# A change to a kernel

A Trainium2 kernel in Tile. Each change is traced through the code before it is run; then its result is given, and at the end why.

## The inputs

From the reference program:

~~~python
D_MODEL = 1024
BATCH = 1
SEQ = 512
DEPTH = 2
CHUNK = 64
N_MIXERS = 4
N_A = len(range(0, DEPTH, N_MIXERS))
N_B = len(range(1, DEPTH, N_MIXERS))
N_C = len(range(2, DEPTH, N_MIXERS))
N_D = len(range(3, DEPTH, N_MIXERS))
EPS = 1e-6
Q_BLOCK = 128
MLA_HEADS = 16
MLA_NOPE = 64
MLA_ROPE = 32
MLA_QK = MLA_NOPE + MLA_ROPE
MLA_V = 64
MLA_Q_RANK = 384
MLA_KV_RANK = 256
ROPE_BASE = 10000.0
ML_HEADS = 4
ML_QK = D_MODEL // 8
ML_V = D_MODEL // 4
GATE_CAP = 15.0
GLA_HEADS = 4
GLA_K = D_MODEL // 8
GLA_V = D_MODEL // 4
GLA_GATE_RANK = 16
GLA_TAU = 16.0
CONV_WIDTH = 31
D_FF = 4 * D_MODEL
kernel_name = 'hybrid_streaming_encoder_block'
~~~

The reference program's inputs, by name, type and shape:

~~~text
x: float32 [1, 512, 1024]
norm_mix: float32 [2, 1024]
norm_ffn: float32 [2, 1024]
mla_w_dq: float32 [1, 1024, 384]
mla_q_norm: float32 [1, 384]
mla_w_uq: float32 [1, 384, 1536]
mla_w_dkv: float32 [1, 1024, 288]
mla_kv_norm: float32 [1, 256]
mla_w_ukv: float32 [1, 256, 2048]
mla_q_gain: float32 [1, 96]
mla_k_gain: float32 [1, 96]
mla_w_o: float32 [1, 1024, 1024]
mlstm_w_in: float32 [1, 1024, 3072]
mlstm_w_if: float32 [1, 1024, 8]
mlstm_b_if: float32 [1, 8]
mlstm_head_norm: float32 [1, 1024]
mlstm_w_o: float32 [1, 1024, 1024]
gla_w_in: float32 [0, 1024, 3072]
gla_w_a1: float32 [0, 1024, 16]
gla_w_a2: float32 [0, 16, 512]
gla_b_a: float32 [0, 512]
gla_head_norm: float32 [0, 1024]
gla_w_o: float32 [0, 1024, 1024]
conv_w_pw1: float32 [0, 1024, 2048]
conv_b_pw1: float32 [0, 2048]
conv_w_dw: float32 [0, 31, 1024]
conv_b_dw: float32 [0, 1024]
conv_ln_g: float32 [0, 1024]
conv_ln_b: float32 [0, 1024]
conv_w_pw2: float32 [0, 1024, 1024]
conv_b_pw2: float32 [0, 1024]
ffn_w1: float32 [2, 1024, 4096]
ffn_w2: float32 [2, 4096, 1024]
~~~

## The kernel

This version passes the check below.

~~~python
import math
from contextlib import ExitStack
import numpy as np
import concourse.bass as bass
import concourse.tile as tile
from concourse import mybir
from concourse._compat import with_exitstack
F32 = mybir.dt.float32
F32R = mybir.dt.float32r
AF = mybir.ActivationFunctionType
ALU = mybir.AluOpType
AX = mybir.AxisListType
P = 128
T = 512
NB = T // P
D = 1024
KD = D // P
DFF = 4096
EPS = 1e-6
H = 16
NOPE = 64
ROPE = 32
QK = 96
VD = 64
QR = 384
KVR = 256
NP_ = H // 2
PAIR_W = 3 * 2 * QK + 2 * 2 * (NOPE + VD)
MH = 4
DK = 128
DV = 256
CAP = 15.0
WMAX = 1088
C_ID = 0
C_U = C_ID + P
C_L = C_U + P
C_MB = C_L + P
C_GQ = C_MB + P
C_GK = C_GQ + QK
C_BIF = C_GK + QK
C_NM = C_BIF + 2 * MH
C_NF = C_NM + 2 * KD
C_QN = C_NF + 2 * KD
C_KN = C_QN + 3
C_HN = C_KN + 2
C_END = C_HN + 8
@with_exitstack
def trunk(ctx: ExitStack, tc, a, yT, dbg=None):
    nc = tc.nc
    mult, add, sub, amax, amin, apow = ALU.mult, ALU.add, ALU.subtract, ALU.max, ALU.min, ALU.pow
    cp = ctx.enter_context(tc.tile_pool(name="cp", bufs=1))
    wp = ctx.enter_context(tc.tile_pool(name="wp", bufs=3))
    up = ctx.enter_context(tc.tile_pool(name="up", bufs=2))
    sp = ctx.enter_context(tc.tile_pool(name="sp", bufs=4))
    pp = ctx.enter_context(tc.tile_pool(name="pp", bufs=2, space=bass.MemoryType.PSUM))
    uid = [0]
    def nm(s):
        uid[0] += 1
        return f"{s}_{uid[0]}"
    def ps_mm():
        return pp.tile([P, 512], F32, tag="mm", bufs=3, name=nm("mm"))
    def ps_tp():
        return pp.tile([P, 512], F32, tag="tp", bufs=4, name=nm("tp"))
    def tmp(dt=F32):
        return up.tile([P, 512], dt, tag="t", bufs=8, name=nm("t"))
    def small(n=16):
        return sp.tile([P, 16], F32, tag="sm", bufs=24, name=nm("sm"))[:, :n]
    def big(dt):
        return up.tile([P, 4, 512], dt, tag="big", bufs=6, name=nm("big"))
    cst = cp.tile([P, C_END], F32, name="cst")
    def xtile():
        return up.tile([P, T], F32, tag="x", bufs=KD, name=nm("x"))
    def load_x():
        for m in range(KD):
            xs[m] = xtile()
            nc.sync.dma_start(xs[m], a["xT"][m])
    xs = {}
    nc.sync.dma_start(cst, a["const"])
    load_x()
    ident = cst[:, C_ID:C_ID + P]
    umask = cst[:, C_U:C_U + P]
    lmask = cst[:, C_L:C_L + P]
    mbig = cst[:, C_MB:C_MB + P]
    ones = cp.tile([P, P], F32, name="ones")
    nc.gpsimd.memset(ones, 1.0)
    nhalf = cp.tile([P, 16], F32, name="nhalf")
    nc.gpsimd.memset(nhalf, -0.5)
    phalf = cp.tile([P, 16], F32, name="phalf")
    nc.gpsimd.memset(phalf, 0.5)
    amask = cp.tile([P, T], F32, name="amask")
    nc.gpsimd.memset(amask, 0.0)
    nc.gpsimd.memset(amask[0:64, T - 64:T], -1e30)
    def load_w(src, n):
        raw = wp.tile([P, WMAX], F32, tag="wr", name=nm("wr"))
        nc.sync.dma_start(raw[:, :n], src)
        hi = wp.tile([P, WMAX], F32R, tag="wh", name=nm("wh"))
        lo = wp.tile([P, WMAX], F32R, tag="wl", name=nm("wl"))
        nc.scalar.copy(hi[:, :n], raw[:, :n])
        nc.vector.tensor_sub(lo[:, :n], raw[:, :n], hi[:, :n].bitcast(F32))
        return hi, lo
    def mm3(out, lh, ll, rh, rl, start, stop):
        nc.tensor.matmul(out, lhsT=lh, rhs=rh, start=start, stop=False)
        nc.tensor.matmul(out, lhsT=lh, rhs=rl, start=False, stop=False)
        nc.tensor.matmul(out, lhsT=ll, rhs=rh, start=False, stop=stop)
    def proj(out, w, off, stride, m, rhs):
        n = len(rhs)
        hi, lo = w
        for k in range(n):
            c = slice(off + k * stride, off + k * stride + m)
            mm3(out, hi[:, c], lo[:, c], rhs[k][0], rhs[k][1], k == 0, k == n - 1)
    def col_stat(sq, scale_ap, dim, with_root=False):
        ps = ps_tp()
        for t in range(NB):
            nc.tensor.matmul(ps[:, 2 * t:2 * t + 2], lhsT=sq[:, t * P:(t + 1) * P], rhs=ones[:, 0:2],
                             start=True, stop=True)
        return ps[:, 0:2 * NB].rearrange("p (t two) -> p t two", two=2)[:, :, 0]
    def rows(r):
        dg = tmp()
        for t in range(NB):
            nc.vector.tensor_scalar_mul(dg[:, t * P:(t + 1) * P], ident, r[:, t:t + 1])
        ps = ps_tp()
        nc.tensor.matmul(ps, lhsT=ones, rhs=dg, start=True, stop=True)
        return ps
    def xsplit(x, g, first, acc):
        hi = up.tile([P, T], F32R, tag="xg", bufs=2 * KD, name=nm("xgh"))
        lo = up.tile([P, T], F32R, tag="xg", bufs=2 * KD, name=nm("xgl"))
        nc.vector.tensor_scalar_mul(hi, x, g)
        nc.vector.scalar_tensor_tensor(lo, x, g, hi.bitcast(F32), op0=mult, op1=sub)
        if first:
            nc.scalar.activation(acc, x, AF.Square)
        else:
            sq = tmp()
            nc.scalar.activation(sq, x, AF.Square)
            nc.gpsimd.tensor_add(acc, acc, sq)
        return hi, lo
    def rms(acc, root=False):
        st = col_stat(acc, None, D)
        u = small(NB)
        nc.vector.tensor_scalar(u, st, 1.0 / D, EPS, op0=mult, op1=add)
        r = cp.tile([P, NB], F32, tag="rms", bufs=3, name=nm("r"))
        nc.gpsimd.tensor_tensor(r, u, nhalf[:, :NB], op=apow)
        if root:
            ri = cp.tile([P, NB], F32, tag="rms", bufs=3, name=nm("ri"))
            nc.gpsimd.tensor_tensor(ri, u, phalf[:, :NB], op=apow)
            return r, ri
        return r
    def rows_sb(r):
        ps = rows(r)
        R = up.tile([P, T], F32, tag="aR", bufs=1, name=nm("R"))
        nc.scalar.copy(R, ps)
        return R
    def prep(gcol):
        acc = up.tile([P, T], F32, tag="aR", bufs=1, name=nm("acc"))
        xg = [xsplit(xs[k], cst[:, gcol + k:gcol + k + 1], k == 0, acc) for k in range(KD)]
        return xg, acc
    def mla():
        xg, acc = prep(C_NM)
        A, B = big(F32R), big(F32R)
        Cq = [up.tile([P, T], F32R, tag="ck", bufs=2, name=nm("ck")) for _ in range(2)]
        cqh = [A[:, 0], A[:, 1], A[:, 2]]
        cql = [B[:, 0], B[:, 1], B[:, 2]]
        ckh = [A[:, 3], Cq[0]]
        ckl = [B[:, 3], Cq[1]]
        sqq = tmp()
        sqk = tmp()
        def zpiece(w, g, hi, lo, acc2, first):
            ps = ps_mm()
            proj(ps, w, 0, P, P, xg)
            nc.scalar.activation(hi, ps, AF.Copy, scale=g)
            nc.vector.scalar_tensor_tensor(lo, ps, g, hi.bitcast(F32), op0=mult, op1=sub)
            if first:
                nc.scalar.activation(acc2, ps, AF.Square)
            else:
                s2 = tmp()
                nc.scalar.activation(s2, ps, AF.Square)
                nc.gpsimd.tensor_add(acc2, acc2, s2)
        w = load_w(a["w_kr"], KD * ROPE)
        ps = ps_mm()
        proj(ps[0:ROPE], w, 0, ROPE, ROPE, xg)
        krT = tmp()
        nc.scalar.copy(krT[0:ROPE], ps[0:ROPE])
        for m in range(2):
            zpiece(load_w(a["w_dkv"][m], D), cst[:, C_KN + m:C_KN + m + 1], ckh[m], ckl[m], sqk, m == 0)
        rx = rms(acc)
        for m in range(3):
            zpiece(load_w(a["w_dq"][m], D), cst[:, C_QN + m:C_QN + m + 1], cqh[m], cql[m], sqq, m == 0)
        rx2 = small(NB)
        nc.vector.tensor_mul(rx2, rx, rx)
        def lat_scale(sq, dim):
            st = col_stat(sq, None, dim)
            u = small(NB)
            nc.vector.scalar_tensor_tensor(u, st, 1.0 / dim, rx2, op0=mult, op1=mult)
            u2 = small(NB)
            nc.vector.tensor_scalar(u2, u, EPS, 0.0, op0=add, op1=add)
            p_ = small(NB)
            nc.gpsimd.tensor_tensor(p_, u2, nhalf[:, :NB], op=apow)
            o = cp.tile([P, NB], F32, name=nm("ls"))
            nc.vector.tensor_mul(o, p_, rx)
            return o
        bsc = lat_scale(sqk, KVR)
        asc = lat_scale(sqq, QR)
        a2 = cp.tile([P, NB], F32, name="a2")
        nc.vector.scalar_tensor_tensor(a2, asc, 1.0 / QK, asc, op0=mult, op1=mult)
        b2 = cp.tile([P, NB], F32, name="b2")
        nc.vector.scalar_tensor_tensor(b2, bsc, 1.0 / QK, bsc, op0=mult, op1=mult)
        a1 = cp.tile([P, NB], F32, name="a1")
        nc.vector.tensor_scalar_mul(a1, asc, QK ** -0.5)
        gq = cst[:, C_GQ:C_GQ + QK]
        gk = cst[:, C_GK:C_GK + QK]
        gn = cp.tile([P, NOPE], F32, name="gn")
        nc.vector.tensor_mul(gn, gq[:, :NOPE], gk[:, :NOPE])
        krp = ps_tp()
        for t in range(NB):
            nc.tensor.transpose(krp[:, t * ROPE:(t + 1) * ROPE], krT[0:ROPE, t * P:(t + 1) * P], ident[0:ROPE, 0:ROPE])
        kr = cp.tile([P, NB, ROPE], F32, name="kr")
        nc.vector.tensor_copy(kr, krp[:, :NB * ROPE].rearrange("p (t r) -> p t r", t=NB))
        scr = tmp()
        rope = tmp()
        nc.sync.dma_start(rope[:, :2 * NB * ROPE], a["rope"])
        cosT = rope[:, :NB * ROPE].rearrange("p (b r) -> p b r", b=NB)
        sinT = rope[:, NB * ROPE:2 * NB * ROPE].rearrange("p (b r) -> p b r", b=NB)
        def sc4(n):
            return scr[:, n * NB * ROPE:(n + 1) * NB * ROPE].rearrange("p (t r) -> p t r", t=NB)
        krsq, kg, t1, t2 = (sc4(n) for n in range(4))
        nc.vector.tensor_mul(krsq, kr, kr)
        kss = small(NB)
        nc.vector.reduce_sum(kss, krsq, axis=AX.X)
        kre = cp.tile([P, NB], F32, name="kre")
        nc.vector.scalar_tensor_tensor(kre, kss, 1.0 / QK, rx2, op0=mult, op1=mult)
        nc.vector.tensor_scalar(kre, kre, EPS, 0.0, op0=add, op1=add)
        kk = cp.tile([P, NB, 2, ROPE], F32, name="kk")
        csg = cp.tile([P, NB, 2, ROPE], F32, name="csg")
        hf = ROPE // 2
        for t in range(NB):
            nc.gpsimd.tensor_mul(kg[:, t], kr[:, t], gk[:, NOPE:QK])
            nc.gpsimd.tensor_mul(csg[:, t, 0], cosT[:, t], gq[:, NOPE:QK])
            nc.gpsimd.tensor_mul(csg[:, t, 1], sinT[:, t], gq[:, NOPE:QK])
        nc.vector.tensor_scalar_mul(csg[:, :, 1, hf:], csg[:, :, 1, hf:], -1.0)
        nc.vector.tensor_mul(t1, kg, cosT)
        nc.vector.tensor_mul(t2, kg, sinT)
        nc.vector.tensor_sub(kk[:, :, 0, 0:hf], t1[:, :, 0:hf], t2[:, :, hf:])
        nc.vector.tensor_add(kk[:, :, 0, hf:], t1[:, :, hf:], t2[:, :, 0:hf])
        nc.vector.tensor_copy(kk[:, :, 1, 0:hf], kk[:, :, 0, hf:])
        nc.vector.tensor_copy(kk[:, :, 1, hf:], kk[:, :, 0, 0:hf])
        if dbg is not None and "kk" in dbg:
            nc.sync.dma_start(dbg["kk"], kk.rearrange("p a b c -> p (a b c)"))
        oT = []
        def vhead(v, t):
            return v[:, t, 0:2 * P].rearrange("p (h e) -> p h e", h=2)
        class Pair:
            pass
        def start_pair(g):
            S = Pair()
            S.f = {}
            S.p = [{}, {}]
            S.pT = [None, None]
            S.w = load_w(a["w_qkv"][g], PAIR_W)
            S.vth = up.tile([P, NB, DV + 2], F32R, tag="v", bufs=5, name=nm("vh"))
            S.vtl = up.tile([P, NB, DV + 2], F32R, tag="v", bufs=5, name=nm("vl"))
            for t in range(NB):
                nc.gpsimd.memset(vhead(S.vth.bitcast(F32), t)[:, :, VD:], 0.0)
                nc.gpsimd.memset(vhead(S.vtl.bitcast(F32), t)[:, :, VD:], 0.0)
            S.sq = sp.tile([P, 2, NB], F32, tag="scq", bufs=4, name=nm("scq"))
            return S
        def pair_tok(S, t):
            hi, lo = S.w
            ps = ps_mm()
            tk = slice(t * P, (t + 1) * P)
            NQ, NK = 2 * QK, 2 * (NOPE + VD)
            for k in range(3):
                c = slice(k * NQ, (k + 1) * NQ)
                mm3(ps[:, 0:NQ], cqh[k][:, tk], cql[k][:, tk], hi[:, c], lo[:, c], k == 0, k == 2)
            for k in range(2):
                c = slice(3 * NQ + k * NK, 3 * NQ + (k + 1) * NK)
                mm3(ps[:, NQ:NQ + NK], ckh[k][:, tk], ckl[k][:, tk], hi[:, c], lo[:, c], k == 0, k == 1)
            q = ps[:, 0:NQ].rearrange("p (h e) -> p h e", h=2)
            kv = ps[:, NQ:NQ + NK].rearrange("p (h e) -> p h e", h=2)
            kn, v = kv[:, :, 0:NOPE], kv[:, :, NOPE:]
            sq = tmp()
            sq_q = sq[:, 0:NQ].rearrange("p (h e) -> p h e", h=2)
            sq_k = sq[:, NQ:NQ + 2 * NOPE].rearrange("p (h e) -> p h e", h=2)
            nc.scalar.activation(sq_q, q, AF.Square)
            nc.scalar.activation(sq_k, kn, AF.Square)
            ss = small(4)
            nc.vector.reduce_sum(ss[:, 0:2], sq_q, axis=AX.X)
            nc.vector.reduce_sum(ss[:, 2:4], sq_k, axis=AX.X)
            u = small(4)
            nc.vector.tensor_scalar(u[:, 0:2], ss[:, 0:2], a2[:, t:t + 1], EPS, op0=mult, op1=add)
            nc.vector.tensor_scalar(u[:, 2:4], ss[:, 2:4], b2[:, t:t + 1], kre[:, t:t + 1], op0=mult, op1=add)
            r = small(4)
            nc.gpsimd.tensor_tensor(r, u, nhalf[:, 0:4], op=apow)
            nc.vector.tensor_scalar_mul(S.sq[:, :, t], r[:, 0:2], a1[:, t:t + 1])
            kb = small(2)
            nc.vector.tensor_scalar_mul(kb, r[:, 2:4], bsc[:, t:t + 1])
            kx = small(2)
            nc.vector.tensor_scalar_mul(kx, r[:, 2:4], rx[:, t:t + 1])
            f = up.tile([P, 4, P], F32, tag="t", bufs=8, name=nm("f"))
            nc.vector.tensor_mul(f[:, 0:2, 0:NOPE], q[:, :, 0:NOPE], gn.unsqueeze(1).broadcast_to([P, 2, NOPE]))
            for h in range(2):
                nc.vector.tensor_mul(f[:, h, NOPE:P].rearrange("p (c r) -> p c r", c=2),
                                     q[:, h, NOPE:QK].unsqueeze(1).broadcast_to([P, 2, ROPE]), csg[:, t])
                nc.vector.tensor_scalar_mul(f[:, 2 + h, 0:NOPE], kn[:, h], kb[:, h:h + 1])
                nc.gpsimd.tensor_scalar(f[:, 2 + h, NOPE:P], kk[:, t].rearrange("p c r -> p (c r)"),
                                        kx[:, h:h + 1], 0.0, op0=mult, op1=add)
            nc.scalar.activation(vhead(S.vth, t)[:, :, 0:VD], v, AF.Copy, scale=bsc[:, t:t + 1])
            nc.vector.scalar_tensor_tensor(vhead(S.vtl, t)[:, :, 0:VD], v, bsc[:, t:t + 1],
                                           vhead(S.vth.bitcast(F32), t)[:, :, 0:VD], op0=mult, op1=sub)
            S.f[t] = f
        def pair_qk(S, t):
            if t == 0:
                S.qkh, S.qkl = big(F32R), big(F32R)
            f = S.f.pop(t)
            tk = slice(t * P, (t + 1) * P)
            pt = ps_tp()
            for j in range(4):
                nc.tensor.transpose(pt[:, j * P:(j + 1) * P], f[:, j], ident)
            p4 = pt.rearrange("p (j e) -> p j e", j=4)
            nc.scalar.copy(S.qkh[:, :, tk], p4)
            nc.vector.tensor_sub(S.qkl[:, :, tk], p4, S.qkh.bitcast(F32)[:, :, tk])
        PT_OFF = [0, 512, 1024, 896]
        def score_mm(S, h, i):
            n = (i + 1) * P
            tk = slice(i * P, n)
            ps = ps_tp()
            mm3(ps[:, :n], S.qkh[:, h, tk], S.qkl[:, h, tk], S.qkh[:, 2 + h, :n], S.qkl[:, 2 + h, :n], True, True)
            if i == 0:
                S.mx = small(NB)
            S.p[h][i] = xtile()
            nc.vector.tensor_tensor_reduce(out=S.p[h][i][:, :n], in0=ps[:, :n], in1=amask[:, T - n:T], scale=1.0,
                                           scalar=-3e38, op0=add, op1=amax, accum_out=S.mx[:, i:i + 1])
        def softmax(S, h):
            sc = S.sq[:, h]
            nb, sm, rs = small(NB), small(NB), small(NB)
            nc.vector.scalar_tensor_tensor(nb, S.mx, -1.0, sc, op0=mult, op1=mult)
            for i in range(NB):
                p_ = S.p[h][i][:, :(i + 1) * P]
                nc.scalar.activation(p_, p_, AF.Exp, scale=sc[:, i:i + 1], bias=nb[:, i:i + 1],
                                     accum_out=sm[:, i:i + 1])
            nc.vector.reciprocal(rs, sm)
            for i in range(NB):
                p_ = S.p[h][i][:, :(i + 1) * P]
                nc.gpsimd.tensor_scalar(p_, p_, rs[:, i:i + 1], 0.0, op0=mult, op1=add)
        def p_bank(S, h, bank):
            if bank == 0:
                S.pT[h] = [up.tile([P, 1280], F32R, tag="pt", bufs=4, name=nm("pt")) for _ in range(2)]
            ph, pl = S.pT[h]
            pt = ps_tp()
            w_ = 0
            for j in ((0,), (1, 3), (2,))[bank]:
                for i in range(j, NB):
                    nc.tensor.transpose(pt[:, w_:w_ + P], S.p[h][i][:, j * P:(j + 1) * P], ident)
                    w_ += P
            c = slice(bank * 512, bank * 512 + w_)
            nc.scalar.copy(ph[:, c], pt[:, :w_])
            nc.vector.tensor_sub(pl[:, c], pt[:, :w_], ph[:, c].bitcast(F32))
        def pv(S, h, j):
            if h == 0 and j == 0:
                S.po = pp.tile([P, 512], F32, tag="po", bufs=1, name=nm("po"))
            ph, pl = S.pT[h]
            c = slice(64 * h, 64 * h + P)
            n = T - j * P
            o = PT_OFF[j]
            mm3(S.po[:, j * P:], S.vth[:, j, c], S.vtl[:, j, c], ph[:, o:o + n], pl[:, o:o + n],
                h == 0 and j == 0, h == 1 and j == NB - 1)
            if h == 1 and j == NB - 1:
                oh = up.tile([P, T], F32R, tag="xg", bufs=2 * KD, name=nm("oh"))
                ol = up.tile([P, T], F32R, tag="xg", bufs=2 * KD, name=nm("ol"))
                nc.scalar.copy(oh, S.po)
                nc.vector.tensor_sub(ol, S.po, oh.bitcast(F32))
                oT.append((oh, ol))
        ORDER = "T0 P0 S0 S1 T1 S2 S3 T2 X0 P1 V0 V1 X1 V2 V3".split()
        pairs = [start_pair(0)]
        for t in range(NB):
            pair_tok(pairs[0], t)
        pairs.append(start_pair(1))
        for t in range(NB):
            pair_qk(pairs[0], t)
        for t in range(2):
            pair_tok(pairs[1], t)
        for n in range(H + 1):
            for o in ORDER:
                c = int(o[1])
                if o[0] == "S" and n < H:
                    score_mm(pairs[n // 2], n % 2, c)
                    if c == NB - 1:
                        softmax(pairs[n // 2], n % 2)
                elif o[0] == "T" and n:
                    p_bank(pairs[(n - 1) // 2], (n - 1) % 2, c)
                elif o[0] == "V" and n:
                    pv(pairs[(n - 1) // 2], (n - 1) % 2, c)
                elif o[0] == "P":
                    g, t = (n + 3) // 2, 2 * ((n + 1) % 2) + c
                    if g < NP_:
                        if t == 0:
                            pairs.append(start_pair(g))
                        pair_tok(pairs[g], t)
                elif o[0] == "X":
                    g, t = (n + 2) // 2, 2 * (n % 2) + c
                    if g < NP_:
                        pair_qk(pairs[g], t)
        load_x()
        out_proj(a["w_oa"], oT)
    def out_proj(wsrc, rhs):
        for m in range(KD):
            ps = ps_mm()
            proj(ps, load_w(wsrc[m], D), 0, P, P, rhs)
            nc.vector.tensor_add(xs[m], xs[m], ps)
    def ffn(layer, last):
        xg, acc = prep(C_NF + layer * KD)
        R = rows_sb(rms(acc))
        for q in range(4):
            hh = [big(F32R) for _ in range(2)]
            hl = [big(F32R) for _ in range(2)]
            hs = []
            for m in range(8):
                ps = ps_mm()
                proj(ps, load_w(a["w1"][layer, q * 8 + m], D), 0, P, P, xg)
                z = tmp()
                nc.vector.scalar_tensor_tensor(z, ps, 0.0, R, op0=amax, op1=mult)
                nc.scalar.activation(z, z, AF.Square)
                h_, l_ = hh[m // 4][:, m % 4], hl[m // 4][:, m % 4]
                nc.gpsimd.tensor_scalar(h_, z, 1.0, 0.0, op0=mult, op1=add)
                nc.vector.tensor_sub(l_, z, h_.bitcast(F32))
                hs.append((h_, l_))
            for m in range(KD):
                ps = ps_mm()
                proj(ps, load_w(a["w2"][layer, q, m], D), 0, P, P, hs)
                nc.vector.tensor_add(xs[m], xs[m], ps)
                if last and q == 3:
                    nc.sync.dma_start(yT[m], xs[m])
    def mlstm():
        xg, acc = prep(C_NM + KD)
        r, ri = rms(acc, root=True)
        R = rows_sb(r)
        out_h = [big(F32R) for _ in range(2)]
        out_l = [big(F32R) for _ in range(2)]
        G = {}
        def gates(gps):
            g = cp.tile([P, NB, 2 * MH], F32, name="gates")
            for t in range(NB):
                nc.vector.scalar_tensor_tensor(g[:, t], gps[t], r[:, t:t + 1], cst[:, C_BIF:C_BIF + 2 * MH],
                                               op0=mult, op1=add)
            nc.scalar.activation(g, g, AF.Tanh, scale=1.0 / CAP)
            e = cp.tile([P, NB, MH], F32, name="g_e")
            nc.scalar.activation(e, g[:, :, MH:], AF.Exp, scale=-CAP)
            u = cp.tile([P, NB, MH], F32, name="g_u")
            nc.vector.tensor_scalar_add(u, e, 1.0)
            l_ = cp.tile([P, NB, MH], F32, name="g_l")
            nc.scalar.activation(l_, u, AF.Ln)
            d = cp.tile([P, NB, MH], F32, name="g_d")
            nc.vector.tensor_scalar_add(d, u, -1.0)
            nc.vector.reciprocal(d, d)
            nc.vector.tensor_mul(d, d, e)
            lf = cp.tile([P, NB, MH], F32, name="g_lf")
            nc.vector.scalar_tensor_tensor(lf, l_, -1.0, d, op0=mult, op1=mult)
            G["lf"] = lf
            lff = lf.rearrange("p t h -> p (t h)")
            ps = ps_tp()
            nc.tensor.matmul(ps[:, 0:16], lhsT=lmask, rhs=lff, start=True, stop=True)
            nc.tensor.matmul(ps[:, 16:32], lhsT=ones, rhs=lff, start=True, stop=True)
            st = cp.tile([P, 2, NB, MH], F32, name="g_st")
            nc.vector.tensor_copy(st.rearrange("p a t h -> p (a t h)"), ps[:, 0:32])
            suf, tot = st[:, 0], st[:, 1]
            li = g[:, :, 0:MH]
            bd = cp.tile([P, NB, MH], F32, name="g_bd")
            nc.vector.tensor_sub(bd, suf, tot)
            nc.vector.scalar_tensor_tensor(bd, li, CAP, bd, op0=mult, op1=add)
            G["bd"] = bd
            cr = cp.tile([P, NB, NB, MH], F32, name="g_cr")
            for j in range(NB - 1):
                nc.vector.scalar_tensor_tensor(cr[:, j, j + 1], li[:, j], CAP, suf[:, j], op0=mult, op1=add)
                for i in range(j + 2, NB):
                    nc.vector.tensor_add(cr[:, j, i], cr[:, j, i - 1], tot[:, i - 1])
                nc.scalar.activation(cr[:, j, j + 1:], cr[:, j, j + 1:], AF.Exp)
                nc.vector.tensor_scalar(cr[:, j, j + 1:], cr[:, j, j + 1:], r[:, j:j + 1], DK ** -0.5,
                                        op0=mult, op1=mult)
            G["cr"] = cr
            cs = cp.tile([P, NB], F32, name="g_cs")
            nc.vector.tensor_scalar_mul(cs, r, DK ** -0.5)
            G["cs"] = cs
        for h in range(MH):
            nv = DV + (2 * MH if h == 0 else 0)
            src = a["w_v0"] if h == 0 else a["w_v"][h - 1]
            ws = [load_w(src[c], 4 * nv) for c in range(2)]
            vh = up.tile([P, NB, DV + 2], F32R, tag="v", bufs=5, name=nm("mvh"))
            vl = up.tile([P, NB, DV + 2], F32R, tag="v", bufs=5, name=nm("mvl"))
            nc.gpsimd.memset(vh.bitcast(F32)[:, :, DV:], 1.0)
            nc.gpsimd.memset(vl.bitcast(F32)[:, :, DV:], 0.0)
            gps = []
            for t in range(NB):
                tk = slice(t * P, (t + 1) * P)
                ps = ps_mm()
                for k in range(KD):
                    hi, lo = ws[k // 4]
                    c = slice((k % 4) * nv, (k % 4 + 1) * nv)
                    mm3(ps[:, :nv], xg[k][0][:, tk], xg[k][1][:, tk], hi[:, c], lo[:, c], k == 0, k == KD - 1)
                nc.scalar.activation(vh[:, t, 0:DV], ps[:, 0:DV], AF.Copy, scale=r[:, t:t + 1])
                nc.vector.scalar_tensor_tensor(vl[:, t, 0:DV], ps[:, 0:DV], r[:, t:t + 1],
                                               vh.bitcast(F32)[:, t, 0:DV], op0=mult, op1=sub)
                if h == 0:
                    gs = small(2 * MH)
                    nc.vector.tensor_copy(gs, ps[:, DV:nv])
                    gps.append(gs)
            if h == 0:
                gates(gps)
            qk = big(F32R)
            for n, wsrc in enumerate((a["w_mq"][h], a["w_mk"][h])):
                ps = ps_mm()
                proj(ps, load_w(wsrc, D), 0, P, P, xg)
                nc.scalar.copy(qk[:, 2 * n], ps)
                nc.vector.tensor_sub(qk[:, 2 * n + 1], ps, qk.bitcast(F32)[:, 2 * n])
            qh, ql, kh, kl = (qk[:, n] for n in range(4))
            ul = tmp()
            for i in range(NB):
                nc.vector.tensor_scalar_mul(ul[:, i * P:(i + 1) * P], umask, G["lf"][:, i, h:h + 1])
            bc = ps_tp()
            nc.tensor.matmul(bc, lhsT=ones, rhs=ul, start=True, stop=True)
            E = tmp()
            nc.scalar.activation(E, bc, AF.Exp)
            dd = tmp()
            for i in range(NB):
                c = slice(i * P, (i + 1) * P)
                nc.vector.scalar_tensor_tensor(dd[:, c], bc[:, c], G["bd"][:, i, h:h + 1], mbig, op0=add, op1=amin)
            nc.scalar.activation(dd, dd, AF.Exp)
            off = [0, 512, 896, 1152]
            ah = up.tile([P, 1280], F32R, tag="pt", bufs=4, name=nm("ah"))
            al = up.tile([P, 1280], F32R, tag="pt", bufs=4, name=nm("al"))
            for j in range(NB):
                n = T - j * P
                ps = ps_tp()
                af = tmp()
                ks = slice(j * P, (j + 1) * P)
                mm3(ps[:, :n], kh[:, ks], kl[:, ks], qh[:, j * P:], ql[:, j * P:], True, True)
                for i in range(j, NB):
                    c = slice((i - j) * P, (i - j + 1) * P)
                    pc = ps[:, (i - j) * P:(i - j + 1) * P]
                    if i == j:
                        nc.vector.scalar_tensor_tensor(af[:, c], pc, G["cs"][:, j:j + 1], dd[:, ks], op0=mult, op1=mult)
                    else:
                        nc.vector.scalar_tensor_tensor(af[:, c], pc, G["cr"][:, j, i, h:h + 1],
                                                       E[:, i * P:(i + 1) * P], op0=mult, op1=mult)
                c = slice(off[j], off[j] + n)
                nc.gpsimd.tensor_scalar(ah[:, c], af[:, :n], 1.0, 0.0, op0=mult, op1=add)
                nc.vector.tensor_sub(al[:, c], af[:, :n], ah[:, c].bitcast(F32))
            sg = []
            for n in range(2):
                ps = ps_mm()
                proj(ps, load_w(a["w_mo"][2 * h + n], D), 0, P, P, xg)
                t_ = tmp()
                nc.vector.tensor_mul(t_, ps, R)
                nc.scalar.activation(t_, t_, AF.Tanh, scale=0.5)
                sg.append(t_)
            hb = [tmp(), tmp()]
            ss = small(NB)
            dn = small(NB)
            for i in range(NB):
                ps = ps_tp()
                for j in range(i + 1):
                    c = slice(off[j] + (i - j) * P, off[j] + (i - j + 1) * P)
                    mm3(ps[:, :DV + 2], ah[:, c], al[:, c], vh[:, j], vl[:, j], j == 0, j == i)
                hv = hb[i // 2][:, (i % 2) * DV:(i % 2 + 1) * DV]
                nc.scalar.copy(hv, ps[:, 0:DV])
                sq = tmp()
                nc.scalar.activation(sq[:, :DV], ps[:, 0:DV], AF.Square, accum_out=ss[:, i:i + 1])
                nc.vector.tensor_copy(dn[:, i:i + 1], ps[:, DV:DV + 1])
            nd = small(NB)
            nc.vector.tensor_scalar_mul(nd, dn, -1.0)
            nc.vector.tensor_tensor(dn, dn, nd, op=amax)
            nc.vector.tensor_tensor(dn, dn, ri, op=amax)
            nc.vector.scalar_tensor_tensor(nd, dn, EPS, dn, op0=mult, op1=mult)
            u = small(NB)
            nc.vector.scalar_tensor_tensor(u, ss, 1.0 / DV, nd, op0=mult, op1=add)
            hr = small(NB)
            nc.gpsimd.tensor_tensor(hr, u, nhalf[:, :NB], op=apow)
            for i in range(NB):
                hv = hb[i // 2][:, (i % 2) * DV:(i % 2 + 1) * DV]
                nc.vector.tensor_scalar_mul(hv, hv, hr[:, i:i + 1])
            gh = small(2)
            nc.vector.tensor_scalar_mul(gh, cst[:, C_HN + 2 * h:C_HN + 2 * h + 2], 0.5)
            for n in range(2):
                ps = ps_tp()
                for i in range(NB):
                    o = (i % 2) * DV + n * P
                    nc.tensor.transpose(ps[:, i * P:(i + 1) * P], hb[i // 2][:, o:o + P], ident)
                t_ = sg[n]
                nc.vector.scalar_tensor_tensor(t_, t_, 1.0, ps, op0=add, op1=mult)
                m = 2 * h + n
                oh, ol = out_h[m // 4][:, m % 4], out_l[m // 4][:, m % 4]
                nc.scalar.activation(oh, t_, AF.Copy, scale=gh[:, n:n + 1])
                nc.vector.scalar_tensor_tensor(ol, t_, gh[:, n:n + 1], oh.bitcast(F32), op0=mult, op1=sub)
        out_proj(a["w_ob"], [(out_h[m // 4][:, m % 4], out_l[m // 4][:, m % 4]) for m in range(KD)])
    mla()
    ffn(0, False)
    mlstm()
    ffn(1, True)
def _tables():
    c = np.zeros((P, C_END), np.float32)
    c[:, C_ID:C_ID + P] = np.eye(P)
    i = np.arange(P)
    c[:, C_U:C_U + P] = i[:, None] <= i[None, :]
    c[:, C_L:C_L + P] = i[:, None] > i[None, :]
    c[:, C_MB:C_MB + P] = np.where(i[:, None] <= i[None, :], 16.0, -1e30)
    half = ROPE // 2
    inv = (np.float32(10000.0) ** (-np.arange(half, dtype=np.float32) / np.float32(half))).astype(np.float32)
    ang = np.arange(T, dtype=np.float32)[:, None] * inv[None, :]
    rope = []
    for f in (np.cos, np.sin):
        v = f(ang.astype(np.float64)).astype(np.float32)
        rope.append(np.concatenate([v, v], axis=1).reshape(NB, P, ROPE).transpose(1, 0, 2).reshape(P, -1))
    return c, np.concatenate(rope, axis=1)
def _layout(i):
    def f(n):
        return np.asarray(i[n], dtype=np.float32)
    def tiles(w):
        k, m = w.shape
        return w.reshape(k // P, P, m // P, P).transpose(2, 1, 0, 3).reshape(m // P, P, k)
    def cols(w):
        k, m = w.shape
        return w.reshape(k // P, P, m).transpose(1, 0, 2).reshape(P, -1)
    o = {}
    o["xT"] = f("x")[0].T.reshape(KD, P, T)
    c, o["rope"] = _tables()
    c[:, C_GQ:C_GQ + QK] = f("mla_q_gain")[0]
    c[:, C_GK:C_GK + QK] = f("mla_k_gain")[0]
    c[:, C_BIF:C_BIF + 2 * MH] = f("mlstm_b_if")[0]
    c[:, C_NM:C_NM + 2 * KD] = f("norm_mix").reshape(2 * KD, P).T
    c[:, C_NF:C_NF + 2 * KD] = f("norm_ffn").reshape(2 * KD, P).T
    c[:, C_QN:C_QN + 3] = f("mla_q_norm").reshape(3, P).T
    c[:, C_KN:C_KN + 2] = f("mla_kv_norm").reshape(2, P).T
    c[:, C_HN:C_HN + 8] = f("mlstm_head_norm").reshape(8, P).T
    o["const"] = c
    o["w_dq"] = tiles(f("mla_w_dq")[0])
    dkv = f("mla_w_dkv")[0]
    o["w_dkv"] = tiles(dkv[:, :KVR])
    o["w_kr"] = cols(dkv[:, KVR:])
    uq = f("mla_w_uq")[0].reshape(3, P, NP_, 2 * QK).transpose(2, 1, 0, 3).reshape(NP_, P, -1)
    ukv = f("mla_w_ukv")[0].reshape(2, P, NP_, 2 * (NOPE + VD)).transpose(2, 1, 0, 3).reshape(NP_, P, -1)
    o["w_qkv"] = np.concatenate([uq, ukv], axis=2)
    o["w_oa"] = tiles(f("mla_w_o")[0])
    w_in = f("mlstm_w_in")[0]
    hq, hv = MH * DK, MH * DV
    o["w_mq"] = tiles(w_in[:, :hq])
    o["w_mk"] = tiles(w_in[:, hq:2 * hq])
    wv = w_in[:, 2 * hq:2 * hq + hv]
    v0 = np.concatenate([wv[:, :DV], f("mlstm_w_if")[0]], axis=1)
    o["w_v0"] = np.stack([cols(v0[:D // 2]), cols(v0[D // 2:])])
    o["w_v"] = np.stack([np.stack([cols(wv[:D // 2, h * DV:(h + 1) * DV]), cols(wv[D // 2:, h * DV:(h + 1) * DV])])
                         for h in range(1, MH)])
    o["w_mo"] = tiles(w_in[:, 2 * hq + hv:])
    o["w_ob"] = tiles(f("mlstm_w_o")[0])
    o["w1"] = np.stack([tiles(w) for w in f("ffn_w1")])
    o["w2"] = np.stack([np.stack([tiles(w[q * D:(q + 1) * D]) for q in range(4)]) for w in f("ffn_w2")])
    return {k: np.ascontiguousarray(v) for k, v in o.items()}
def kernel(**inputs):
    import concourse.bacc as bacc
    from concourse.bass_utils import run_bass_kernel_spmd
    nc = bacc.Bacc("TRN2", target_bir_lowering=False, num_devices=1)
    host = _layout(inputs)
    arrays = {f"in_{k}": v for k, v in host.items()}
    aps = {k: nc.dram_tensor(f"in_{k}", v.shape, mybir.dt.from_np(v.dtype), kind="ExternalInput").ap()
           for k, v in host.items()}
    out = nc.dram_tensor("out_yT", (KD, P, T), F32, kind="ExternalOutput").ap()
    with tile.TileContext(nc) as tc:
        trunk(tc, aps, out)
    res = run_bass_kernel_spmd(nc, [arrays], core_ids=[0])
    yT = res.results[0]["out_yT"]
    return np.ascontiguousarray(yT.reshape(D, T).T).reshape(1, T, D)
~~~

## The check

Each version is built for the chip and then run in the instruction-level simulator with its race detector on. The run must end, and the outputs must be finite and agree with the reference within bounds. A version can fail by a data race, a semaphore race, a deadlock, NaN or inf, wrong values, a read of memory that it has not written, or a refusal by the build. The simulator fills memory that was never written with NaN and refuses most reads of bytes that still belong to an earlier tile. Tile gives a tile its slot at its first write; tiles of one tag take their slots in the order in which the code first writes them, while other ready work may be reordered; a deadlock over slots is found when the kernel is built.

## Change 1, to the kernel above

~~~diff
--- before.py
+++ after.py
@@ -53,6 +53,13 @@
     up = ctx.enter_context(tc.tile_pool(name="up", bufs=2))
     sp = ctx.enter_context(tc.tile_pool(name="sp", bufs=4))
     pp = ctx.enter_context(tc.tile_pool(name="pp", bufs=2, space=bass.MemoryType.PSUM))
+    class InOrder:
+        def __init__(self, eng):
+            self.eng = eng
+        def __getattr__(self, op):
+            f = getattr(self.eng, op)
+            return lambda *args, **kw: tc.keep_in_program_order(f(*args, **kw))
+    pe = InOrder(nc.tensor)
     uid = [0]
     def nm(s):
         uid[0] += 1
@@ -99,9 +106,9 @@
         nc.vector.tensor_sub(lo[:, :n], raw[:, :n], hi[:, :n].bitcast(F32))
         return hi, lo
     def mm3(out, lh, ll, rh, rl, start, stop):
-        nc.tensor.matmul(out, lhsT=lh, rhs=rh, start=start, stop=False)
-        nc.tensor.matmul(out, lhsT=lh, rhs=rl, start=False, stop=False)
-        nc.tensor.matmul(out, lhsT=ll, rhs=rh, start=False, stop=stop)
+        pe.matmul(out, lhsT=lh, rhs=rh, start=start, stop=False)
+        pe.matmul(out, lhsT=lh, rhs=rl, start=False, stop=False)
+        pe.matmul(out, lhsT=ll, rhs=rh, start=False, stop=stop)
     def proj(out, w, off, stride, m, rhs):
         n = len(rhs)
         hi, lo = w
@@ -111,7 +118,7 @@
     def col_stat(sq, scale_ap, dim, with_root=False):
         ps = ps_tp()
         for t in range(NB):
-            nc.tensor.matmul(ps[:, 2 * t:2 * t + 2], lhsT=sq[:, t * P:(t + 1) * P], rhs=ones[:, 0:2],
+            pe.matmul(ps[:, 2 * t:2 * t + 2], lhsT=sq[:, t * P:(t + 1) * P], rhs=ones[:, 0:2],
                              start=True, stop=True)
         return ps[:, 0:2 * NB].rearrange("p (t two) -> p t two", two=2)[:, :, 0]
     def rows(r):
@@ -119,7 +126,7 @@
         for t in range(NB):
             nc.vector.tensor_scalar_mul(dg[:, t * P:(t + 1) * P], ident, r[:, t:t + 1])
         ps = ps_tp()
-        nc.tensor.matmul(ps, lhsT=ones, rhs=dg, start=True, stop=True)
+        pe.matmul(ps, lhsT=ones, rhs=dg, start=True, stop=True)
         return ps
     def xsplit(x, g, first, acc):
         hi = up.tile([P, T], F32R, tag="xg", bufs=2 * KD, name=nm("xgh"))
@@ -211,7 +218,7 @@
         nc.vector.tensor_mul(gn, gq[:, :NOPE], gk[:, :NOPE])
         krp = ps_tp()
         for t in range(NB):
-            nc.tensor.transpose(krp[:, t * ROPE:(t + 1) * ROPE], krT[0:ROPE, t * P:(t + 1) * P], ident[0:ROPE, 0:ROPE])
+            pe.transpose(krp[:, t * ROPE:(t + 1) * ROPE], krT[0:ROPE, t * P:(t + 1) * P], ident[0:ROPE, 0:ROPE])
         kr = cp.tile([P, NB, ROPE], F32, name="kr")
         nc.vector.tensor_copy(kr, krp[:, :NB * ROPE].rearrange("p (t r) -> p t r", t=NB))
         scr = tmp()
@@ -313,7 +320,7 @@
             tk = slice(t * P, (t + 1) * P)
             pt = ps_tp()
             for j in range(4):
-                nc.tensor.transpose(pt[:, j * P:(j + 1) * P], f[:, j], ident)
+                pe.transpose(pt[:, j * P:(j + 1) * P], f[:, j], ident)
             p4 = pt.rearrange("p (j e) -> p j e", j=4)
             nc.scalar.copy(S.qkh[:, :, tk], p4)
             nc.vector.tensor_sub(S.qkl[:, :, tk], p4, S.qkh.bitcast(F32)[:, :, tk])
@@ -348,7 +355,7 @@
             w_ = 0
             for j in ((0,), (1, 3), (2,))[bank]:
                 for i in range(j, NB):
-                    nc.tensor.transpose(pt[:, w_:w_ + P], S.p[h][i][:, j * P:(j + 1) * P], ident)
+                    pe.transpose(pt[:, w_:w_ + P], S.p[h][i][:, j * P:(j + 1) * P], ident)
                     w_ += P
             c = slice(bank * 512, bank * 512 + w_)
             nc.scalar.copy(ph[:, c], pt[:, :w_])
@@ -456,8 +463,8 @@
             G["lf"] = lf
             lff = lf.rearrange("p t h -> p (t h)")
             ps = ps_tp()
-            nc.tensor.matmul(ps[:, 0:16], lhsT=lmask, rhs=lff, start=True, stop=True)
-            nc.tensor.matmul(ps[:, 16:32], lhsT=ones, rhs=lff, start=True, stop=True)
+            pe.matmul(ps[:, 0:16], lhsT=lmask, rhs=lff, start=True, stop=True)
+            pe.matmul(ps[:, 16:32], lhsT=ones, rhs=lff, start=True, stop=True)
             st = cp.tile([P, 2, NB, MH], F32, name="g_st")
             nc.vector.tensor_copy(st.rearrange("p a t h -> p (a t h)"), ps[:, 0:32])
             suf, tot = st[:, 0], st[:, 1]
@@ -514,7 +521,7 @@
             for i in range(NB):
                 nc.vector.tensor_scalar_mul(ul[:, i * P:(i + 1) * P], umask, G["lf"][:, i, h:h + 1])
             bc = ps_tp()
-            nc.tensor.matmul(bc, lhsT=ones, rhs=ul, start=True, stop=True)
+            pe.matmul(bc, lhsT=ones, rhs=ul, start=True, stop=True)
             E = tmp()
             nc.scalar.activation(E, bc, AF.Exp)
             dd = tmp()
@@ -581,7 +588,7 @@
                 ps = ps_tp()
                 for i in range(NB):
                     o = (i % 2) * DV + n * P
-                    nc.tensor.transpose(ps[:, i * P:(i + 1) * P], hb[i // 2][:, o:o + P], ident)
+                    pe.transpose(ps[:, i * P:(i + 1) * P], hb[i // 2][:, o:o + P], ident)
                 t_ = sg[n]
                 nc.vector.scalar_tensor_tensor(t_, t_, 1.0, ps, op0=add, op1=mult)
                 m = 2 * h + n
~~~

### Trace

1. The diff, hunk by hunk.
 - Set-up: adds `class InOrder` and `pe = InOrder(nc.tensor)`. Each call through `pe` issues the TensorE op and passes its result to `tc.keep_in_program_order`.
 - `mm3`: its three matmuls go through `pe`. This reaches `proj` (tag "mm"), `pair_tok` ("mm"), `score_mm` ("tp"), `pv` ("po") and the mLSTM products.
 - `col_stat`, `rows`: matmuls into "tp".
 - `krp` transposes, `pair_qk` transposes, `p_bank` transposes: "tp".
 - `gates`: two matmuls into "tp". mLSTM `bc` matmul and the final transposes: "tp".
 No shape, index, tag, `bufs` or flag is altered.

2. Operands and names. Does the wrapper alter an argument? `lambda *args, **kw: tc.keep_in_program_order(f(*args, **kw))` forwards everything unchanged, and no caller uses the returned value. `ident`, `ones` and `lmask` are written before use as before. The body of `keep_in_program_order` is not printed; its name says that the wrapped instructions keep the code's order. No `nc.tensor.` call remains outside the wrapper, so all TensorE work becomes one chain in code order. No arithmetic changes.

3. What the chain can break. A tile takes its slot at first write, and the slot is free again after all its accessors. Formerly, ready TensorE work could pass a matmul that had no slot. Now a matmul without a slot stops every later one. The question for each tag: does code order ever need a slot whose last reader on TensorE comes later in the code?

4. Tag "x", `bufs=KD` = 8. The first eight tiles are read by `prep`. Head n writes four tiles at S0..S3 of trip n, and T0, T1, T2 of trip n+1 read them. While head n is written, head n-1 holds at most four; head n-2 ended at T2 of trip n-1. At most 4 + 4 = 8, closed by `ORDER`, where T2 of a trip precedes the next trip's S0.

5. Tag "pt", `bufs=4`: two per head, first written at T0 of trip n and read through V3 of the same trip. At most two are live in code order, so it closes. Tag "big", `bufs=6`: A and B hold two, each pair two. Pair 2's first write is X0 at n=2, since `(n + 2) // 2` = 2 and t = 0. Pair 0's last score is S3 at n=1, so 2 + 2 (pair 1) + 2 (pair 2) = 6. It closes.

6. Tag "t", `bufs=8`, for the `f` tiles. Pair 0 leaves four until `pair_qk(pairs[0], t)`. Then two of pair 1 wait, and each trip adds two and pops two. With one `sq` scratch the peak is well under eight. "wh" and "wl", three each: a pair's weights end at its t=3 token step, before the next pair's load. Both close.

7. Tag "v", `bufs=5`, two tiles per pair (`S.vth`, `S.vtl`). When is pair 2 started? `g, t = (n + 3) // 2, 2 * ((n + 1) % 2) + c`. At n=0: g=1, t=2 and 3. At n=1: g=2, t=0 at P0, so `start_pair(2)` runs there, and P1 does t=1. At n=2: g=2, t=2 at P0 and t=3 at P1.
 Slots at n=1 P0: pair 0 holds two, pair 1 holds two, and pair 2's `vth` memset takes the fifth. Pair 2's `vtl` memset is the sixth first write and must wait for a tile of pair 0.

8. When does pair 0 release a "v" tile? The readers are `pv(pairs[(n - 1) // 2], (n - 1) % 2, c)`. Head 0 is at n=1 and head 1 at n=2. Both `S.vth[:, j, c]` and `S.vtl[:, j, c]` are read up to j=3, which is V3 at n=2. So pair 2's `vtl` has no slot before V3 of trip 2 has run.

9. Does this wait reach TensorE? `pair_tok` fills a `ps_mm()` tile, and one of its readers is
 `nc.vector.scalar_tensor_tensor(vhead(S.vtl, t)[:, :, 0:VD], v, bsc[:, t:t + 1], ...)`,
 where `v` is a view of that PSUM tile. This instruction writes `vtl`, so it cannot run until `vtl` has its slot. Hence each "mm" tile of pair 2 stays held until then, although its other readers (squares, `f`, `vth`) can finish.

10. Counting "mm", `bufs=3`, for pair 2:
 - n=1 P0, t=0: first held slot.
 - n=1 P1, t=1: second held slot.
 - n=2 P0, t=2: third held slot.
 - n=2 P1, t=3: its first matmul needs a fourth slot.
 Tiles of earlier pairs are released before these: pair 1's t=3 step is at n=0 and its `vtl` has its slot. They give no further room, as three is the total.

11. Order inside trip 2: `T0 P0 S0 S1 T1 S2 S3 T2 X0 P1 V0 V1 X1 V2 V3`. P1 precedes V0. With the chain, the V3 matmuls come after the P1 matmuls. The cycle is:
 P1 (pair 2, t=3) matmul waits for an "mm" slot → that slot waits for the `vtl` write of t=0, 1 or 2 → that write waits for the sixth "v" tile's slot → that slot waits for V3 at n=2 → V3 waits, by program order, for P1.
 Without the chain, V0..V3 needed only "po", `pT` and pair 0's `v`, so they passed P1 and broke the cycle.

12. Could the cycle be avoided elsewhere? Could `vtl` take the fifth slot in place of `vth`? First writes of a tag follow code order, and `S.vth` is memset before `S.vtl`. Even swapped, one of the two would lack a slot, and both tiles' writers read `ps`. Could pair 0 free a tile at V0? No, j=3 reads the same tile. Could VectorE or GpSimd reorder around it? The blocked writes lack memory, so no order of those engines helps. Is P1 at n=2 skipped? `g < NP_` is 2 < 8, so it runs.

13. Remaining places. `ffn` and `out_proj` drain each "mm" tile by VectorE right after `proj`. mLSTM holds two "v" tiles per head, freed in code order. "po" has one buffer, read by `oh` and `ol` before the next pair's V0. PSUM totals 3 + 4 + 1 = 8 banks, unchanged. On hazards, the Trainium skill's PSUM page says that matmuls start and complete in program order; nothing here adds an unordered access.

14. Weighing. The only fault found is the slot cycle through "v" (five buffers), "mm" (three) and the TensorE chain at trip n=2. It does not depend on timing: both slot counts are fixed and the chain fixes the order. Since slots are assigned at build, the scheduler should run out of schedulable work there. The one reservation is the unprinted body of `keep_in_program_order`. The forecast is a deadlock.

Verdict before the run: it deadlocks (chance of passing: 5 in 100).

### Result

The version deadlocked.

~~~text
DeadlockException: Deadlock detected!
Tile vl_190_919 (needed by I-921, InstMemset from kernel.py::269) is waiting for a slot of tag 'v' of pool 'up' (bufs=5); all of that tag's slots are held by vh_126_640, vh_189_918, vh_88_455, vl_127_641, vl_89_456.
Tile wh_430_2000 (needed by I-2002, InstTensorCopy from kernel.py::105) is waiting for a slot of tag 'wh' of pool 'wp' (bufs=3); all of that tag's slots are held by wh_187_914, wh_268_1276, wh_349_1638.
Tile wr_742_3362 (needed by I-3363, InstDMACopy from kernel.py::102) is waiting for a slot of tag 'wr' of pool 'wp' (bufs=3); all of that tag's slots are held by wr_429_1998, wr_510_2360, wr_591_2722.
Tile mm_253_1200 (needed by I-1201, InstMatmult from kernel.py::61) is waiting for a slot of tag 'mm' of pool 'pp' (bufs=3); all of that tag's slots are held by mm_192_929, mm_215_1028, mm_228_1099.
If the tiles on a line above must be live at the same time, raise bufs= for their tag or give some of them another tag.
  line 670, in kernel: with tile.TileContext(nc) as tc:
~~~

## Trying a fix

Step 11 found this cycle: vl_190 waits while vh_88, vl_89, vh_126, vl_127 and vh_189 fill tag "v"; mm_192, mm_215 and mm_228 fill "mm", so mm_253 stops TensorE. P1 must follow V3; a sixth "v" buffer adds 4128 bytes to nearly full SBUF.

~~~diff
--- before.py
+++ after.py
@@ -376,5 +376,5 @@
                 nc.vector.tensor_sub(ol, S.po, oh.bitcast(F32))
                 oT.append((oh, ol))
-        ORDER = "T0 P0 S0 S1 T1 S2 S3 T2 X0 P1 V0 V1 X1 V2 V3".split()
+        ORDER = "T0 P0 S0 S1 T1 S2 S3 T2 X0 V0 V1 X1 V2 V3 P1".split()
         pairs = [start_pair(0)]
         for t in range(NB):
~~~

At most three "mm" tiles await the missing `vtl`: t=0, t=1, then t=2. V3 now runs before t=3 and frees both old "v" tiles; later pairs repeat this. Each X step reads `f` tiles made in the previous trip, so moving P1 loses no data, and the live "t" tiles do not grow. No space is added. The remaining risk is a later cycle hidden by this one; code order through `mlstm` and both `ffn` calls appears to close. Chance of passing: 90 in 100.

The patched version passed the check.

The run confirms that with P1 after V3 the build finds no slot cycle and the values hold; the patched version was not run on a chip. This cures the fault for the check and keeps `pe` whole. It gives up the place of P1's TensorE work between X0 and V0; the same work now comes after V3. "P1 must follow V3" holds only with the present buffer counts. "Each X step reads `f` tiles made in the previous trip" fails at n=0: those are made before the loop.

## Why change 1 failed

The deciding rule is that a tile takes its slot at first write, as the check's text says, from a fixed count per tag, its `bufs`. Once TensorE keeps code order, a matmul without a slot also stops the later matmuls that would free one. The message does not print that last edge; it follows from `pe` and `ORDER`. In the passing kernel the V matmuls were free to pass the blocked P1.

On a chip. The build stops while the instructions are being ordered, so no program exists and nothing reaches a chip.

The trace in hindsight. The forecast was right. Steps 7 to 11 decided it, and they hold.

Step 2 rested on the name `keep_in_program_order`, whose body is not printed. The deadlock, and the pass once only `ORDER` had changed, agree with that reading. Step 11's claim that V0 to V3 formerly passed P1 is an inference, supported by the earlier pass but not printed by any run. The trace did not count tag "tp" under the new order; the message lists no wait on it, and the patched version built with its four buffers.

To carry over. When a change pins one engine's instructions to code order, walk that order tag by tag and ask whether any first write needs a slot whose last reader on that engine comes later. Follow the wait through tiles held by a blocked writer, as 'mm' was held here by the write to `S.vtl`. Such a first write is a deadlock if the wait reaches that last reader itself or an instruction that the engine must issue before it. In the patched order pair 2's `vtl` still waits for V3 of trip 2, but no TensorE instruction before V3 waits for `vtl`.
